# A change to a kernel

A Trainium2 kernel in Tile. Each change is traced through the code before it is run; then its result is given, and at the end why.

## The inputs

From the reference program:

~~~python
D_MODEL = 2048
BATCH = 1
SEQ = 256
DEPTH = 1
DEC_BATCH = 1
DEC_SEQ = 64
PAST_LEN = 128
CHUNK = 64
Q_BLOCK = 128
EPS = 1e-6
NEG = -1e30
N_BRANCH = 4
BRANCH_W = D_MODEL // 4
HEAD_D = 64
H_A = BRANCH_W // HEAD_D
H_B = BRANCH_W // HEAD_D
N_PREV_CHUNKS = 8
B_REACH = N_PREV_CHUNKS * CHUNK
REL_CLIP = 256
H_C = BRANCH_W // (2 * HEAD_D)
T5_BUCKETS = 32
T5_MAX_DIST = 512
H_D = BRANCH_W // HEAD_D
MLA_NOPE = 64
MLA_ROPE = 32
MLA_V = 64
Q_LORA = 3 * D_MODEL // 16
KV_LORA = D_MODEL // 16
ROPE_THETA = 10000.0
MLA_SCALE = (MLA_NOPE + MLA_ROPE) ** -0.5
IN_WIDTHS = (3 * BRANCH_W, 3 * BRANCH_W, 3 * BRANCH_W, Q_LORA + KV_LORA + MLA_ROPE,
             N_BRANCH * BRANCH_W, N_BRANCH * D_MODEL)
D_IN = sum(IN_WIDTHS)
SPLIT_POINTS = tuple(int(c) for c in np.cumsum(IN_WIDTHS)[:-1])
kernel_name = 'hybrid_streaming_encoder_step'
_first_inputs = setup_inputs
_narrow_inputs = setup_inputs
~~~

The reference program's inputs, by name, type and shape:

~~~text
x_prompt: float32 [1, 256, 2048]
x_sample: float32 [1, 64, 2048]
cache_sb_k: float32 [1, 1, 128, 8, 64]
cache_sb_v: float32 [1, 1, 128, 8, 64]
cache_band_k: float32 [1, 1, 128, 8, 64]
cache_band_v: float32 [1, 1, 128, 8, 64]
cache_diff_k: float32 [1, 1, 128, 4, 2, 64]
cache_diff_v: float32 [1, 1, 128, 4, 128]
cache_mla_ckv: float32 [1, 1, 128, 128]
cache_mla_krope: float32 [1, 1, 128, 32]
norm_pre: float32 [1, 2048]
norm_post: float32 [1, 2048]
w_in: float32 [1, 2048, 15392]
band_bias: float32 [1, 513, 8]
t5_table: float32 [32, 4]
diff_lambda: float32 [1, 4, 64]
diff_subln: float32 [1, 128]
mla_q_norm: float32 [1, 384]
mla_w_q_up: float32 [1, 384, 768]
mla_kv_norm: float32 [1, 128]
mla_w_kv_up: float32 [1, 128, 1024]
w_branch: float32 [1, 4, 512, 2048]
w_out: float32 [1, 2048, 2048]
~~~

## The kernel

This version passes the check below. Parts that the changes do not touch are left out, as marked.

~~~python
import math
from contextlib import ExitStack
import numpy as np
import concourse.bass as bass
import concourse.tile as tile
from concourse import mybir
from concourse._compat import with_exitstack
F32 = mybir.dt.float32
F32R = mybir.dt.float32r
AF = mybir.ActivationFunctionType
OP = mybir.AluOpType
AX = mybir.AxisListType
D = 2048
KC = D // 128
SP = 256
SS = 64
T = SP + SS
PAST = 128
EPS = 1e-6
NEG = -1e30
DIN = 15392
# ... lines 22 to 35 stand in the diff
    ce[:, C_MD:C_MD + 128] = i[:, None] < i[None, :]
    m = (i[:64, None] < i[None, :64]).astype(np.float32)
    ce[:64, C_MS:C_MS + 64] = m
    ce[:64, C_MS + 64:C_MS + 128] = m
    inv = np.float32(10000.0) ** (-np.arange(0, 32, 2, dtype=np.float32) / np.float32(32))
    pos = np.concatenate([np.arange(SP), PAST + np.arange(SS)]).astype(np.float32)
    ang = pos[None, :] * inv[:, None]
    cos, sin = np.cos(ang), np.sin(ang)
    for b in (0, 64):
        ce[b:b + 64, C_CS:C_CS + T] = np.concatenate([cos, cos, -sin, sin])
    rel = np.arange(384) - 255
    n = np.abs(rel)
    nf = np.maximum(n, 1).astype(np.float32)
    large = 8 + (np.log(nf / np.float32(8)) / np.float32(math.log(64.0)) * np.float32(8)).astype(np.int32)
    bucket = np.where(rel > 0, 16, 0) + np.where(n < 8, n, np.minimum(large, 15))
    ce[bucket, C_OH + np.arange(384)] = 1.0
    return cp, ce
@with_exitstack
def hybrid_streaming_kernel(ctx, tc, ins, outs):
    nc = tc.nc
    ctx.enter_context(tc.manual_schedule())
    PSUM = bass.MemoryType.PSUM
    def flat(ap, spec):
        return ap.rearrange(spec)
    x_p = flat(ins["x_prompt"], "b s d -> (b s) d")
    x_s = flat(ins["x_sample"], "b s d -> (b s) d")
# ... lines 62 to 64 left out
    w_qup = ins["w_qup"]
    w_kr = ins["w_kr"]
    w_kvup = flat(ins["mla_w_kv_up"], "l r e -> (l r) e")
    o_xp = flat(outs["xp"], "b s d -> (b s) d")
    o_xs = flat(outs["xs"], "b s d -> (b s) d")
    def rows(ap):
        names = "l b s" + "".join(" d%d" % i for i in range(len(ap.shape) - 3))
        tail = " ".join("d%d" % i for i in range(len(ap.shape) - 3))
        return ap.rearrange(f"{names} -> (l b s) ({tail})")
    O = {k: rows(v) for k, v in outs.items() if k not in ("xp", "xs")}
    CK = {"A": rows(ins["cache_sb_k"]), "B": rows(ins["cache_band_k"]), "C": rows(ins["cache_diff_k"])}
    CV = {"A": rows(ins["cache_sb_v"]), "B": rows(ins["cache_band_v"]), "C": rows(ins["cache_diff_v"])}
    c_ckv = rows(ins["cache_mla_ckv"])
    c_kr = rows(ins["cache_mla_krope"])
    OUTK = {"A": ("sb_k_p", "sb_k_s"), "B": ("band_k_p", "band_k_s"), "C": ("diff_k_p", "diff_k_s")}
    OUTV = {"A": ("sb_v_p", "sb_v_s"), "B": ("band_v_p", "band_v_s"), "C": ("diff_v_p", "diff_v_s")}
    cpool = ctx.enter_context(tc.tile_pool(name="cpool", bufs=1))
    wpool = ctx.enter_context(tc.tile_pool(name="wpool", bufs=1))
    xpool = ctx.enter_context(tc.tile_pool(name="xpool", bufs=1))
    sgpool = ctx.enter_context(tc.tile_pool(name="sgpool", bufs=1))
    dpool = ctx.enter_context(tc.tile_pool(name="dpool", bufs=1, space=bass.MemoryType.DRAM))
    psm = ctx.enter_context(tc.tile_pool(name="psm", bufs=2, space=PSUM))
    psa = ctx.enter_context(tc.tile_pool(name="psa", bufs=4, space=PSUM))
    def att():
        return psa.tile([128, 512], F32, name="att", tag="att", bufs=4)
# ... lines 90 to 113 stand in the diff
        r = rbc[rows, i:i + 1, cols]
        return r if n == 1 else r.to_broadcast([rows.stop - rows.start, n, w])
    def scaled(out, ps, n, i=0, rows=slice(0, 128), cols=slice(0, T)):
        nc.vector.tensor_tensor(out, ps, rb(n, i, rows, cols), op=OP.mult)
    NRAW, NHL = 4, 3
    units = []
    def std_unit(src, kn, cols, mm, post=None):
        units.append(dict(src=src, kn=kn, cols=cols, mm=mm, post=post))
    def emit_load(u):
        n = u["kn"] * u["cols"]
        raw = wpool.tile([128, 1024], F32, name="raw", tag="raw", bufs=NRAW)
        nc.sync.dma_start(raw[:, :n].rearrange("p (k c) -> p k c", k=u["kn"]),
                          u["src"].rearrange("(k p) c -> p k c", p=128))
        u["raw"] = raw
    def emit_split(u):
        n = u["kn"] * u["cols"]
        hi = wpool.tile([128, 1024], F32R, name="whi", tag="whi", bufs=NHL)
        raw = u["raw"][:, :n]
        if u.get("pack"):
            hl = hi.rearrange("p (k o c) -> p k o c", o=2, c=u["cols"])
            raw = raw.rearrange("p (k c) -> p k c", c=u["cols"])
            nc.scalar.activation(hl[:, :, 0, :], raw, AF.Copy)
# ... lines 136 to 145 left out
        nc.vector.tensor_tensor(l, raw, h.bitcast(F32), op=OP.subtract)
        u["hi"], u["lo"] = hi, lo
    def mm3(out, wh, wl, xh, xl, first, last):
        nc.tensor.matmul(out, wh, xh, start=first, stop=False)
        nc.tensor.matmul(out, wh, xl, start=False, stop=False)
        nc.tensor.matmul(out, wl, xh, start=False, stop=last)
    def group(wsrc, r0, c0, KN, xh, xl, post, x0=0, pers=4):
        box = {}
        def mk(j):
            def mm(u):
                if j == 0:
                    box["ps"] = psm.tile([128, 2, 512], F32, name="pm", tag="pm", bufs=2)
# ... lines 158 to 160 left out
                for kk in range(pers):
                    k = j * pers + kk
                    for m in range(2):
                        mm3(ps[:, m, :T], h[:, kk, m * 128:(m + 1) * 128], l[:, kk, m * 128:(m + 1) * 128],
                            xh()[:, x0 + k, :], xl()[:, x0 + k, :], k == 0, k == KN - 1)
            return mm
        for j in range(KN // pers):
            last = j == KN // pers - 1
            std_unit(wsrc[r0 + j * pers * 128:r0 + (j + 1) * pers * 128, c0:c0 + 256], pers, 256, mk(j),
                     (lambda: post(box["ps"])) if last else None)
    XH, XL = (lambda: xhi), (lambda: xlo)
# ... lines 172 to 184 stand in the diff
            except StopIteration:
                gens.remove(g)
    class Queue(list):
        def append(self, g):
            super().append([g, 0])
    light, heavy = Queue(), Queue()
    def defer(fn, n=2):
        later.append([slot[0] + n, fn])
    def run_background():
        for e in list(later):
            if e[0] <= slot[0]:
# ... lines 196 to 202 stand in the diff
        p1 = p1_ctx.enter_context(tc.tile_pool(name="p1", bufs=1))
# ... lines 204 to 210 stand in the diff
        R["tri"] = ce[:, C_TRI:C_TRI + 128]
        mdz = p1.tile([128, 256], F32, name="mdz")
        nc.gpsimd.memset(mdz, 0.0)
        nc.gpsimd.memset(mdz[0:64, 192:256], NEG)
# ... lines 215 to 217 left out
        nc.scalar.dma_start(sm[:, 0:3], ins["mla_q_norm"].rearrange("l (k p) -> p (l k)", p=128))
        nc.scalar.dma_start(sm[:, 3:4], ins["mla_kv_norm"].rearrange("l (k p) -> p (l k)", p=128))
        nc.scalar.dma_start(sm[:, 4:5], ins["diff_subln"].rearrange("l (k p) -> p (l k)", p=128))
        dl = ins["diff_lambda"].rearrange("l i d -> (l i d)")
# ... lines 222 to 226 left out
        nc.scalar.dma_start(tab[0:32, :], ins["t5_table"])
        R["tab"] = tab
        scr = dpool.tile([128, 12, 384], F32, name="scr")
        R["scr"] = scr
        bb = ins["bb"]
# ... lines 232 to 237 stand in the diff
        nc.vector.tensor_tensor(pr, lv[:, :, 0, :], lv[:, :, 1, :], op=OP.mult)
        nc.vector.tensor_reduce(sm[:, 8:10], pr, axis=AX.X, op=OP.add)
        nc.scalar.activation(sm[:, 10:12], sm[:, 8:10], AF.Exp)
        nc.vector.tensor_tensor(sm[:, 12:13], sm[:, 11:12], sm[:, 10:11], op=OP.subtract)
        nc.vector.tensor_scalar(sm[:, 13:14], sm[:, 12:13], -LAM_INIT, None, op0=OP.add)
        nc.vector.memset(sm[:, 14:15], 1.0)
        nc.vector.tensor_copy(sm[64:128, 14:15], sm[64:128, 13:14])
        nc.vector.tensor_scalar(sm[:, 15:16], sm[:, 4:5], 1.0 - LAM_INIT, None, op0=OP.mult)
        yield
        ps = att()
        nc.tensor.matmul(ps[0:4, :384], R["tab"], R["oh"], start=True, stop=True)
# ... lines 249 to 255 left out
    def toeplitz(dst, h, c0, n, r=128):
        s = R["scr"][0, h]
        nc.gpsimd.dma_start(dst, bass.AP(tensor=s.tensor, offset=s.offset + 127 + c0,
                                         ap=[[12 * 384 - 1, r], [1, n]]))
    def load_bias(heads):
        p1 = R["p1"]
# ... lines 262 to 272 left out
    def copy_on(i, out, in_):
        if i % 2 == 0:
            nc.vector.tensor_copy(out, in_)
        else:
            nc.scalar.activation(out, in_, AF.Copy)
# ... lines 278 to 294 left out
        for (blk, dst, src, kr) in (
                (0, (0, 256), 0, 128), (1, (128, 256), 256, 128)):
# ... lines 297 to 314 left out
    def gate_post(n, m0):
        def post(ps):
            s = R["p1"].tile([128, 2, T], F32, name="sg1", tag="sg1", bufs=1)
            scaled(s, ps[:, :, :T], 2)
            fresh = not done.get(("o", n, m0)) and not done.get(("o", n, m0 + 1))
            if fresh:
                nc.scalar.activation(gate[:, n, m0:m0 + 2, :], s, AF.Silu)
            else:
                nc.scalar.activation(s, s, AF.Silu)
            for i in range(2):
                m = m0 + i
                if done.get(("o", n, m)):
                    nc.vector.tensor_tensor(gate[:, n, m, :], gate[:, n, m, :], s[:, i, :], op=OP.mult)
                elif not fresh:
                    nc.vector.tensor_copy(gate[:, n, m, :], s[:, i, :])
                done[("g", n, m)] = True
        return post
    def transposes_pt(z):
        p1 = R["p1"]
        zt = p1.tile([128, 1024], F32, name="zt", tag="t1", bufs=2)
        for j in range(2):
            tp = att()
            for b in range(3):
                nc.tensor.transpose(tp[:, b * 128:(b + 1) * 128], z[:, j * 384 + b * 128:j * 384 + (b + 1) * 128], ident)
            copy_on(j, zt[:, j * 384:(j + 1) * 384], tp[:, :384])
        tp = att()
        nc.tensor.transpose(tp[:, 0:128], z[:, 832:960], ident)
        nc.tensor.transpose(tp[:, 128:256], z[:, 768:896], ident)
        copy_on(1, zt[:, 768:1024], tp[:, 0:256])
# ... lines 344 to 353 stand in the diff
        z = p1.tile([128, 1024], F32, name="z", tag="t0", bufs=2)
        mx = p1.tile([128, 16], F32, name="mx", tag="mx", bufs=4)
        st = p1.tile([128, 16], F32, name="st", tag="st", bufs=4)
        S = [att(), att()]
        SSp = att()
        if kind == "D":
# ... lines 360 to 366 left out
            scale = MLA_SCALE
        else:
# ... lines 369 to 373 left out
            scale = 1.0
        softmax_front(S, SSp, bias, bsamp, scale, z, mx, st)
        yield 1
        rs = st[:, 8:13]
        nc.vector.reciprocal(rs, st[:, 0:5])
# ... lines 379 to 397 left out
        tp = att()
# ... lines 399 to 401 left out
        tp = att()
# ... lines 403 to 414 left out
        nc.vector.tensor_tensor(oc[:, 0, 256:320], oc[:, 0, 256:320], o[:, 320:384], op=OP.add)
        nc.scalar.activation(oc[:, 1, :], oc[:, 0, :], AF.Square)
        yield 2
        ps = att()
        nc.tensor.matmul(ps[:, :T], ones, oc[:, 1, :], start=True, stop=True)
        rnorm(oc[:, 2, :], ps[:, :T], 128)
        yield
        nc.vector.scalar_tensor_tensor(oc[:, 0, :], oc[:, 0, :], sm[:, 15:16], oc[:, 2, :], op0=OP.mult, op1=OP.mult)
        put(n, 2 * hf + p, oc[:, 0, :])
    def rnorm(dst, ss, n):
        nc.scalar.activation(dst, ss, AF.Sqrt, bias=eps, scale=1.0 / n)
        nc.vector.reciprocal(dst, dst)
    def attn_stick(n, hf, p, q, k, v):
        p1 = R["p1"]
        t0 = p1.tile([128, 1024], F32, name="a0", tag="t0", bufs=2)
        t1 = p1.tile([128, 1024], F32, name="a1", tag="t1", bufs=2)
        t2 = p1.tile([128, 1024], F32, name="a2", tag="t2", bufs=2)
        S = [att(), att(), att()]
# ... lines 433 to 435 left out
                             start=True, stop=True)
        nc.tensor.matmul(S[2][:, 0:128], k[:, p, 320:448], qblk(q, p), start=True, stop=True)
        nc.tensor.matmul(S[2][:, 128:256], k[:, p, 256:384], qblk(q, p), start=True, stop=True)
        rg = ((0, 384), (384, 768), (768, 1024))
# ... lines 440 to 446 stand in the diff
        nc.vector.tensor_tensor(t2, t2, t0, op=OP.add)
        nc.vector.tensor_tensor(t1, t1, t0, op=OP.subtract)
        def mask(t):
            d = t[:, 0:768].rearrange("p (j b c) -> p j b c", j=2, b=3)[:, :, 0:3:2, :]
            md = R["ce"][:, C_MD:C_MD + 128].rearrange("p (j b c) -> p j b c", j=1, b=1).to_broadcast([128, 2, 2, 128])
            nc.vector.tensor_tensor(d, d, md, op=OP.mult)
            nc.vector.tensor_tensor(t[:, 896:1024], t[:, 896:1024], R["ce"][:, C_MS:C_MS + 128], op=OP.mult)
        mask(t2)
        yield 2
        L = [att(), att(), att()]
        tri = R["tri"]
        for j in range(2):
            a = j * 384
            nc.tensor.matmul(L[j][:, 0:256], tri, t2[:, a:a + 256], start=True, stop=False)
            nc.tensor.matmul(L[j][:, 128:256], ones, t2[:, a + 256:a + 384], start=False, stop=True)
            nc.tensor.matmul(L[j][:, 256:384], tri, t2[:, a + 256:a + 384], start=True, stop=True)
        nc.tensor.matmul(L[2][:, 0:128], tri, t2[:, 768:896], start=True, stop=False)
        nc.tensor.matmul(L[2][:, 0:128], ones, t2[:, 896:1024], start=False, stop=True)
        nc.tensor.matmul(L[2][:, 128:256], tri, t2[:, 896:1024], start=True, stop=True)
# ... lines 466 to 468 left out
        yield
        mask(t1)
        yield 2
        pv64(t1, v, p * 128, n, 2 * hf + p, False)
    def half_branch(kind, n, hf, col):
        H = {}
        def post_q(ps):
# ... lines 476 to 480 left out
            scaled(q[0:64, :, 0:320], ps[0:64, :, :T], 2, 1, h0)
            scaled(q[64:128, :, 384:640], ps[64:128, :, 0:256], 2, 1, h1, slice(0, 256))
            scaled(q[64:128, :, 320:384], ps[64:128, :, 256:320], 2, 1, h1, slice(256, 320))
            H["q"] = q
            kp = p1.tile([128, 256], F32, name="kp", tag="kp", bufs=2)
            nc.gpsimd.dma_start(kp, CK[kind][:, hf * 256:hf * 256 + 256])
            H["kp"] = kp
        def post_k(ps):
            p1 = R["p1"]
            k = p1.tile([128, 2, 448], F32, name="k", tag="k", bufs=5)
            H["k"] = k
            scaled(k[:, :, 0:320], ps[:, :, :T], 2)
# ... lines 493 to 507 stand in the diff
                r0 = 64 if kind == "B" else 0
                nc.sync.dma_start(O[OUTK[kind][1]][r0:r0 + 64, c0:c0 + 256], kst[0:64, 2, :])
            defer(store)
            yield
            tp = att()
            for p in range(2):
                nc.tensor.transpose(tp[:, p * 128:(p + 1) * 128], H["kp"][:, p * 128:(p + 1) * 128], ident)
            nc.scalar.activation(k[:, :, 320:448], tp[:, 0:256].rearrange("p (a c) -> p a c", a=2), AF.Copy)
# ... lines 516 to 522 stand in the diff
            nc.gpsimd.dma_start(v[:, 2, :], CV[kind][:, hf * 256:hf * 256 + 256])
# ... lines 524 to 537 stand in the diff
                r0 = 64 if kind == "B" else 0
                nc.sync.dma_start(O[OUTV[kind][1]][r0:r0 + 64, c0:c0 + 256], v[0:64, 3, :])
            defer(store)
            for p in range(2):
                if kind == "A":
                    heavy.append(attn_stick(n, hf, p, H["q"], H["k"], v))
                elif kind == "B":
# ... lines 545 to 553 stand in the diff
        M["qd"] = p1.tile([128, 3, T], F32, name="qd", tag="t0", bufs=2)
        M["kvd"] = p1.tile([128, 3, T], F32, name="kvd", tag="t1", bufs=2)
        scaled(M["kvd"][:, 0:1, :], ps[:, 1:2, :T], 1)
        scaled(M["qd"][:, 2:3, :], ps[:, 0:1, :T], 1)
        nc.scalar.activation(M["kvd"][:, 1, :], M["kvd"][:, 0, :], AF.Square)
        cs = p1.tile([128, 160], F32, name="ckvst", tag="lvst")
        nc.gpsimd.dma_start(cs[:, 0:128], c_ckv)
        nc.gpsimd.dma_start(cs[:, 128:160], c_kr)
        M["cs"] = cs
        M["kr"] = sgpool.tile([96, 448], F32, name="kr", tag="sg", bufs=4)
        light.append(kv_norm())
    def kv_norm():
        p1 = R["p1"]
        yield 2
        kvd = M["kvd"]
        ps = att()
        nc.tensor.matmul(ps[:, :T], ones, kvd[:, 1, :], start=True, stop=True)
        rnorm(kvd[:, 2, :], ps[:, :T], 128)
        nc.vector.scalar_tensor_tensor(kvd[:, 0, :], kvd[:, 0, :], R["sm"][:, 3:4], kvd[:, 2, :], op0=OP.mult, op1=OP.mult)
        M["ch"] = sgpool.tile([128, 448], F32R, name="ch", tag="sg", bufs=4)
        M["cl"] = sgpool.tile([128, 448], F32R, name="cl", tag="sg", bufs=4)
        nc.scalar.activation(M["ch"][:, 0:T], kvd[:, 0, :], AF.Copy)
        nc.vector.tensor_tensor(M["cl"][:, 0:T], kvd[:, 0, :], M["ch"][:, 0:T].bitcast(F32), op=OP.subtract)
        yield
        tp = att()
        nc.tensor.transpose(tp[:, 0:128], M["cs"][:, 0:128], ident)
        nc.tensor.transpose(tp[0:32, 128:256], M["cs"][:, 128:160], ident)
# ... lines 581 to 583 left out
        nc.vector.tensor_tensor(M["cl"][:, T:448], pc, M["ch"][:, T:448].bitcast(F32), op=OP.subtract)
        nc.vector.tensor_copy(M["kr"][64:96, T:448], tp[0:32, 128:256])
        yield
        tp = att()
# ... lines 588 to 597 left out
    def post_d0(ps):
        p1 = R["p1"]
        qd = M["qd"]
        scaled(qd[:, 0:2, :], ps[:, :, :T], 2)
        sq = p1.tile([128, 3, T], F32, name="sq", tag="t2", bufs=2)
# ... lines 603 to 605 left out
    def q_norm():
        p1 = R["p1"]
        yield 2
        qd, sq = M["qd"], M["sq"]
        ps = att()
# ... lines 611 to 614 left out
        M["qh"] = p1.tile([128, 3, T], F32R, name="qh", tag="t1", bufs=2)
        M["ql"] = p1.tile([128, 3, T], F32R, name="ql", tag="t2", bufs=2)
# ... lines 617 to 620 left out
        nc.vector.tensor_tensor(M["ql"], qd, M["qh"].bitcast(F32), op=OP.subtract)
    def krope_units():
        box = {}
        def mk(j):
            def mm(u):
                if j == 0:
                    box["ps"] = psm.tile([128, 2, 512], F32, name="pm", tag="pm", bufs=2)
# ... lines 628 to 633 left out
            return mm
        def post():
            p1, ps, ce, kr = R["p1"], box["ps"], R["ce"], M["kr"]
            ka = p1.tile([96, 2, T], F32, name="ka", tag="rt", bufs=1)
            nc.scalar.activation(ka[0:64, 0, :], ps[64:128, 0, :T], AF.Copy)
            nc.vector.tensor_tensor(ka[0:64, 0, :], ka[0:64, 0, :], ps[0:64, 0, :T], op=OP.add)
            nc.vector.tensor_tensor(ka[0:64, 0, :], ka[0:64, 0, :], rbc[0:64, 0, :], op=OP.mult)
            nc.vector.tensor_tensor(kr[64:96, 0:T], ka[0:32, 0, :], ce[0:32, C_CS:C_CS + T], op=OP.mult)
            nc.vector.tensor_tensor(ka[64:96, 1, :], ka[32:64, 0, :], ce[32:64, C_CS:C_CS + T], op=OP.mult)
            nc.vector.tensor_tensor(kr[64:96, 0:T], kr[64:96, 0:T], ka[64:96, 1, :], op=OP.add)
            light.append(prep())
        def prep():
# ... lines 646 to 652 stand in the diff
            ks = p1.tile([128, 3, 32], F32, name="krst", tag="krst")
            nc.vector.tensor_copy(ks[:, 0:2, :], tp[:, 0:64].rearrange("p (a c) -> p a c", a=2))
            nc.vector.tensor_copy(ks[0:64, 2, :], tp[0:64, 64:96])
            def store():
                nc.sync.dma_start(O["krope_p"].rearrange("(t p) c -> p t c", p=128), ks[:, 0:2, :])
                nc.sync.dma_start(O["krope_s"], ks[0:64, 2, :])
            defer(store)
# ... lines 660 to 692 stand in the diff
            h = u["hi"][:, :768].rearrange("p (k c) -> p k c", c=256)
            l = u["lo"][:, :768].rearrange("p (k c) -> p k c", c=256)
            ps = psm.tile([128, 2, 512], F32, name="pm", tag="pm", bufs=2)
            box["ps"] = ps
            for j in range(2):
                for k in range(3):
                    mm3(ps[:, j, :T], h[:, k, j * 128:(j + 1) * 128], l[:, k, j * 128:(j + 1) * 128],
                        M["qh"][:, k, :], M["ql"][:, k, :], k == 0, k == 2)
        def post():
            p1, ps, ce = R["p1"], box["ps"], R["ce"]
            if p % 2 == 0:
                M["q"] = p1.tile([96, 4, T], F32, name="qm", tag="q", bufs=3)
            q = M["q"]
            i = 2 * (p % 2)
            c = ce[64:96, C_CS:C_CS + T].rearrange("p (o c) -> p o c", o=1).to_broadcast([32, 2, T])
            s = ce[96:128, C_CS:C_CS + T].rearrange("p (o c) -> p o c", o=1).to_broadcast([32, 2, T])
            t = p1.tile([96, 2, T], F32, name="rt", tag="rt", bufs=1)
            nc.scalar.activation(q[0:64, i:i + 2, :], ps[0:64, :, :T], AF.Copy)
# ... lines 711 to 740 stand in the diff
    SG = {}
    def merge_post(n):
        def post(ps):
            s = sgpool.tile([128, 2, T], F32, name="sg", tag="sg", bufs=4)
            scaled(s, ps[:, :, :T], 2)
            nc.scalar.activation(s, s, AF.Sigmoid)
            SG[n] = s
        return post
    def open_phase2():
        while light or heavy or later:
            slot[0] += 1
# ... lines 752 to 754 left out
        P2["ghi"] = pool.tile([128, 16, T], F32R, name="ghi")
        P2["glo"] = pool.tile([128, 16, T], F32R, name="glo")
        P2["yhi"] = pool.tile([128, 16, T], F32R, name="yhi")
        P2["ylo"] = pool.tile([128, 16, T], F32R, name="ylo")
        P2["pool"] = pool
    def split_gated(n):
        def fn():
            g = gate[:, n]
            h, l = P2["ghi"][:, 4 * n:4 * n + 4, :], P2["glo"][:, 4 * n:4 * n + 4, :]
            for m in range(4):
                nc.scalar.activation(h[:, m], g[:, m], AF.Copy)
                nc.vector.tensor_tensor(l[:, m], g[:, m], h[:, m].bitcast(F32), op=OP.subtract)
        return fn
    def branch_post(i, n, dp):
        def post(ps):
            pool = P2["pool"]
            if i == 0:
                P2["acc"] = pool.tile([128, 2, T], F32, name="acc", tag="acc", bufs=2)
                nc.vector.tensor_tensor(P2["acc"], ps[:, :, :T], SG[n], op=OP.mult)
                return
            acc = P2["acc"]
            t = pool.tile([128, 2, T], F32, name="yt", tag="yt", bufs=2)
            nc.vector.tensor_tensor(t, ps[:, :, :T], SG[n], op=OP.mult)
            nc.vector.tensor_tensor(acc, acc, t, op=OP.add)
            if i == 3:
                yh, yl = P2["yhi"][:, 2 * dp:2 * dp + 2, :], P2["ylo"][:, 2 * dp:2 * dp + 2, :]
                nc.scalar.activation(yh, acc, AF.Copy)
                nc.vector.tensor_tensor(yl, acc, yh.bitcast(F32), op=OP.subtract)
        return post
    GH, GL = (lambda: P2["ghi"]), (lambda: P2["glo"])
    order = (3, 0, 1, 2)
    pre = {}
    for dp in range(8):
        def branch(i, n):
            group(w_br, n * 512, dp * 256, 4, GH, GL, branch_post(i, n, dp), x0=4 * n)
        if dp == 0:
            for n in order:
                win(COL_M + n * D, merge_post(n))
            base = len(units) - 4
            for i in range(4):
                pre[base + i] = ([open_phase2] if i == 0 else []) + [split_gated(order[i])]
            for i, n in enumerate(order):
                branch(i, n)
        else:
            for i, n in enumerate(order):
                win(COL_M + n * D + dp * 256, merge_post(n))
                branch(i, n)
    E = {}
# ... lines 803 to 814 stand in the diff
            yg = sgpool.tile([128, 2, T], F32, name="yg", tag="sg", bufs=4)
# ... lines 816 to 834 stand in the diff
                    yield
                    tr()
                light.append(gen())
        return post
    YH, YL = (lambda: P2["yhi"]), (lambda: P2["ylo"])
# ... lines 840 to 848 stand in the diff
        for k in range(4 * c, 4 * c + 4):
            tp = att()
            for t, n in TN:
                nc.tensor.transpose(tp[:, t * 128:t * 128 + n], xt[:n, t, k * 128:(k + 1) * 128], ident[:n, :n])
            nc.scalar.activation(xhi[:, k, :], tp[:, :T], AF.Copy, scale=npre[:, k:k + 1])
            nc.vector.scalar_tensor_tensor(xlo[:, k, :], tp[:, :T], npre[:, k:k + 1], xhi[:, k, :].bitcast(F32),
                                           op0=OP.mult, op1=OP.subtract)
    def x_stats():
        nc.scalar.activation(junk, xt[:, 0, :], AF.Square, accum_out=rstat[:, 0:1])
        nc.vector.scalar_tensor_tensor(junk[0:64], xt[0:64, 2, :], 1.0, xt[0:64, 2, :], op0=OP.mult, op1=OP.mult,
                                       accum_out=rstat[0:64, 2:3])
        nc.scalar.activation(junk, xt[:, 1, :], AF.Square, accum_out=rstat[:, 1:2])
        nc.scalar.activation(rstat[:, 3:5], rstat[:, 0:2], AF.Sqrt, bias=eps, scale=1.0 / D)
        nc.scalar.activation(rstat[0:64, 5:6], rstat[0:64, 2:3], AF.Sqrt, bias=eps[0:64], scale=1.0 / D)
        nc.vector.reciprocal(rstat[:, 3:5], rstat[:, 3:5])
        nc.vector.reciprocal(rstat[0:64, 5:6], rstat[0:64, 5:6])
    def x_rbc():
        tp = att()
        for t, n in TN:
            nc.tensor.transpose(tp[:, t * 128:t * 128 + n], rstat[:n, 3 + t:4 + t].to_broadcast([n, 128]), ident[:n, :n])
        nc.scalar.activation(rbc[:, 0, :], tp[:, :T], AF.Copy)
        nc.vector.tensor_scalar(rbc[:, 1, :], tp[:, :T], 0.125, None, op0=OP.mult)
        ppool_ctx.close()
        open_phase1()
        light.append(setup_small())
        nc.scalar.dma_start(O["band_k_s"][0:64, :], CK["B"][64:128, :])
# ... lines 875 to 881 stand in the diff
    for i, u in enumerate(units):
        slot[0] = i
        if i + NRAW - 1 < len(units):
            emit_load(units[i + NRAW - 1])
        for fn in pre.get(i, ()):
            fn()
        if i + AHEAD < len(units):
            emit_split(units[i + AHEAD])
        if i in before:
            before[i]()
# ... lines 892 to 918 stand in the diff
        "diff_lambda", "diff_subln", "mla_q_norm", "mla_kv_norm", "mla_w_kv_up", "w_branch", "w_out"]
_OUTS = [("xp", (1, SP, D)), ("xs", (1, SS, D)),
         ("sb_k_p", (1, 1, SP, 8, 64)), ("sb_v_p", (1, 1, SP, 8, 64)),
# ... lines 922 to 928 left out
def kernel(**inputs):
# ... lines 930 to 932 left out
    arrays = {n: np.ascontiguousarray(inputs[n]) for n in _INS}
    arrays["bb"] = np.ascontiguousarray(np.asarray(inputs["band_bias"])[0, 511:127:-1, :].T)
    wq = np.asarray(inputs["mla_w_q_up"])[0].reshape(384, 8, 96)
    arrays["w_qup"] = np.ascontiguousarray(np.concatenate([wq, wq[:, :, 80:96], wq[:, :, 64:80]], axis=2)).reshape(384, 1024)
    kr = np.asarray(inputs["w_in"])[0, :, COL_D + 512:COL_D + 544]
    arrays["w_kr"] = np.ascontiguousarray(np.concatenate([kr, kr[:, 16:32], kr[:, 0:16]], axis=1))
    arrays["cp"], arrays["ce"] = make_consts()
    feed, ins, outs = {}, {}, {}
    for n, a in arrays.items():
        feed[f"in_{n}"] = a
        ins[n] = nc.dram_tensor(f"in_{n}", a.shape, mybir.dt.from_np(a.dtype), kind="ExternalInput").ap()
    for n, s in _OUTS:
        outs[n] = nc.dram_tensor(f"out_{n}", s, F32, kind="ExternalOutput").ap()
# ... lines 946 to 949 left out
~~~

## The check

Each version is built for the chip and then run in the instruction-level simulator with its race detector on. The run must end, and the outputs must be finite and agree with the reference within bounds. A version can fail by a data race, a semaphore race, a deadlock, NaN or inf, wrong values, a read of memory that it has not written, or a refusal by the build. The simulator fills memory that was never written with NaN and refuses most reads of bytes that still belong to an earlier tile. Tile gives a tile its slot at its first write; tiles of one tag take their slots in the order in which the code first writes them, while other ready work may be reordered; a deadlock over slots is found when the kernel is built.

## Change 1, to the kernel above

~~~diff
--- before.py
+++ after.py
@@ -22,14 +22,12 @@
 COL_A, COL_B, COL_C, COL_D, COL_G, COL_M = 0, 1536, 3072, 4608, 5152, 7200
 MLA_SCALE = 96.0 ** -0.5
 LAM_INIT = 0.8 - 0.6 * math.exp(-0.0)
-C_ID, C_ONE = 0, 128
-NCP = 256
+NCP = 128
 C_TRI, C_MD, C_MS, C_CS, C_OH = 0, 128, 256, 384, 704
 NCE = 1088
 def make_consts():
     cp = np.zeros((128, NCP), np.float32)
-    cp[:, C_ID:C_ID + 128] = np.eye(128)
-    cp[:, C_ONE:C_ONE + 128] = 1.0
+    cp[:, 0:128] = np.eye(128)
     ce = np.zeros((128, NCE), np.float32)
     i = np.arange(128)
     ce[:, C_TRI:C_TRI + 128] = i[:, None] > i[None, :]
@@ -90,24 +88,25 @@
     ppool_ctx = ExitStack()
     ppool = ppool_ctx.enter_context(tc.tile_pool(name="ppool", bufs=1))
     xt = ppool.tile([128, 3, D], F32, name="xt")
-    for c in range(4):
+    ident = cpool.tile([128, NCP], F32, name="ident")
+    npre = cpool.tile([128, KC], F32, name="npre")
+    nc.sync.dma_start(ident, ins["cp"])
+    def load_x(c):
         cs = slice(c * 512, (c + 1) * 512)
-        nc.scalar.dma_start(xt[:, 0:2, cs], x_p[:, cs].rearrange("(t p) d -> p t d", p=128))
-        nc.scalar.dma_start(xt[0:64, 2, cs], x_s[:, cs])
-        if c == 0:
-            cst = cpool.tile([128, NCP], F32, name="cst")
-            nc.scalar.dma_start(cst, ins["cp"])
-            npre = cpool.tile([128, KC], F32, name="npre")
-            nc.scalar.dma_start(npre, ins["norm_pre"].rearrange("l (k p) -> p (l k)", p=128))
+        nc.sync.dma_start(xt[:, 0:2, cs], x_p[:, cs].rearrange("(t p) d -> p t d", p=128))
+        nc.sync.dma_start(xt[0:64, 2, cs], x_s[:, cs])
+    load_x(0)
+    nc.scalar.dma_start(npre, ins["norm_pre"].rearrange("l (k p) -> p (l k)", p=128))
     npost = cpool.tile([128, KC], F32, name="npost")
     nc.scalar.dma_start(npost, ins["norm_post"].rearrange("l (k p) -> p (l k)", p=128))
     eps = cpool.tile([128, 1], F32, name="eps")
     nc.gpsimd.memset(eps, EPS)
-    ident = cst[:, C_ID:C_ID + 128]
-    ones = cst[:, C_ONE:C_ONE + 128]
+    ones = cpool.tile([128, 128], F32, name="ones")
+    nc.gpsimd.memset(ones, 1.0)
     xhi = xpool.tile([128, KC, T], F32R, name="xhi", tag="xhi")
     xlo = xpool.tile([128, KC, T], F32R, name="xlo", tag="xlo")
     gate = xpool.tile([128, 4, 4, T], F32, name="gate", tag="gate")
+    rstat = cpool.tile([128, 8], F32, name="rstat")
     rbc = cpool.tile([128, 2, T], F32, name="rbc")
     def rb(n, i=0, rows=slice(0, 128), cols=slice(0, T)):
         w = cols.stop - cols.start
@@ -172,13 +171,14 @@
     def win(c0, post):
         group(w_in, 0, c0, KC, XH, XL, post)
     later = []
-    MAXH = 2
+    MAXH, STEPS = 2, 1
     slot = [0]
-    def step(gens, lim=None):
-        act = gens if lim is None else gens[:lim]
-        for g in list(act):
-            if g[1] > slot[0]:
+    def step(gens, active=None, steps=None):
+        n = 0
+        for g in list(gens if active is None else gens[:active]):
+            if g[1] > slot[0] or (steps and n == steps):
                 continue
+            n += 1
             try:
                 w = next(g[0])
                 g[1] = slot[0] + (w or 1)
@@ -196,7 +196,7 @@
                 later.remove(e)
                 e[1]()
         step(light)
-        step(heavy, MAXH)
+        step(heavy, 1 if slot[0] <= M["last_q"] else MAXH, STEPS)
     R = {}
     p1_ctx = ExitStack()
     def open_phase1():
@@ -204,7 +204,7 @@
         R["p1"] = p1
         ce = p1.tile([128, C_OH], F32, name="ce")
         nc.scalar.dma_start(ce, ins["ce"][:, 0:C_OH])
-        oh = p1.tile([128, 384], F32, name="oh", tag="t2", bufs=2)
+        oh = p1.tile([128, 384], F32, name="oh", tag="sg1", bufs=1)
         nc.scalar.dma_start(oh, ins["ce"][:, C_OH:NCE])
         R["oh"] = oh
         R["ce"] = ce
@@ -232,6 +232,7 @@
         nc.scalar.dma_start(scr[:, 0:8, :], bass.AP(tensor=bb.tensor, offset=bb.offset,
                                                     ap=[[0, 128], [384, 8], [1, 384]]))
     def setup_small():
+        yield 6
         sm, p1 = R["sm"], R["p1"]
         lv = R["lv"].rearrange("p (a b d) -> p a b d", a=2, b=2)
         pr = p1.tile([128, 2, 64], F32, name="lvp", tag="lvp")
@@ -344,10 +345,11 @@
         return zt
     def attn_softmax(kind, n, hf, p, q, k, v, bias_heads=None):
         p1 = R["p1"]
+        if kind == "D":
+            yield 2
         if bias_heads is not None:
             bp, bsamp = load_bias(bias_heads)
             bias = [bp[:, 0], bp[:, 1 if len(bias_heads) > 1 else 0]]
-            yield
         else:
             bias = [R["mdz"]] * 2
             bsamp = R["mdz"][:, 0:192]
@@ -440,7 +442,7 @@
         for s, (a, b) in zip(S, rg):
             nc.scalar.activation(t0[:, a:b], s[:, :b - a], AF.Abs)
             nc.vector.tensor_scalar(t1[:, a:b], s[:, :b - a], 0.0, None, op0=OP.min)
-            nc.vector.tensor_scalar(t2[:, a:b], s[:, :b - a], 0.0, None, op0=OP.max)
+            nc.scalar.activation(t2[:, a:b], s[:, :b - a], AF.Relu)
         nc.scalar.activation(t0, t0, AF.Exp, scale=-1.0)
         nc.scalar.activation(t0, t0, AF.Ln, bias=1.0)
         yield
@@ -493,15 +495,18 @@
             light.append(k_prep())
         def k_prep():
             p1, k = R["p1"], H["k"]
-            yield
+            yield 2
             kst = p1.tile([128, 3, 256], F32, name="kst", tag="kst", bufs=1)
+            tp = att()
+            for b in range(2):
+                for p in range(2):
+                    nc.tensor.transpose(tp[:, b * 256 + p * 128:b * 256 + p * 128 + 128], k[:, p, b * 128:(b + 1) * 128],
+                                        ident)
+            ts = att()
             for p in range(2):
-                tp = att()
-                for b in range(2):
-                    nc.tensor.transpose(tp[:, b * 128:(b + 1) * 128], k[:, p, b * 128:(b + 1) * 128], ident)
-                nc.tensor.transpose(tp[0:64, 256:384], k[:, p, 256:320], ident)
-                nc.vector.tensor_copy(kst[:, 0:2, p * 128:(p + 1) * 128], tp[:, 0:256].rearrange("p (a c) -> p a c", a=2))
-                nc.vector.tensor_copy(kst[0:64, 2, p * 128:(p + 1) * 128], tp[0:64, 256:384])
+                nc.tensor.transpose(ts[0:64, p * 128:(p + 1) * 128], k[:, p, 256:320], ident)
+            nc.vector.tensor_copy(kst[:, 0:2, :], tp.rearrange("p (a c) -> p a c", a=2))
+            nc.scalar.activation(kst[0:64, 2, :], ts[0:64, 0:256], AF.Copy)
             c0 = hf * 256
             def store():
                 nc.sync.dma_start(O[OUTK[kind][0]][:, c0:c0 + 256].rearrange("(t p) c -> p t c", p=128), kst[:, 0:2, :])
@@ -516,7 +521,7 @@
         def post_v(ps):
             p1 = R["p1"]
             vt = p1.tile([128, 2, T], F32, name="vt", tag="vt", bufs=1)
-            scaled(vt, ps[:, :, :T], 2)
+            nc.scalar.activation(vt, ps[:, :, :T], AF.Copy)
             v = p1.tile([128, 4, 256], F32, name="v", tag="v", bufs=3)
             H["v"] = v
             nc.gpsimd.memset(v[64:128, 3, :], 0.0)
@@ -524,14 +529,18 @@
             light.append(v_prep(vt))
         def v_prep(vt):
             v = H["v"]
-            yield
+            yield 2
+            tp = att()
+            for b in range(2):
+                for p in range(2):
+                    nc.tensor.transpose(tp[:, b * 256 + p * 128:b * 256 + p * 128 + 128], vt[:, p, b * 128:(b + 1) * 128],
+                                        ident)
+            ts = att()
             for p in range(2):
-                tp = att()
-                for b in range(2):
-                    nc.tensor.transpose(tp[:, b * 128:(b + 1) * 128], vt[:, p, b * 128:(b + 1) * 128], ident)
-                nc.tensor.transpose(tp[0:64, 256:384], vt[:, p, 256:320], ident)
-                nc.vector.tensor_copy(v[:, 0:2, p * 128:(p + 1) * 128], tp[:, 0:256].rearrange("p (a c) -> p a c", a=2))
-                nc.vector.tensor_copy(v[0:64, 3, p * 128:(p + 1) * 128], tp[0:64, 256:384])
+                nc.tensor.transpose(ts[0:64, p * 128:(p + 1) * 128], vt[:, p, 256:320], ident)
+            for b in range(2):
+                nc.scalar.activation(v[:, b, :], tp[:, b * 256:(b + 1) * 256], AF.Copy, scale=rstat[:, 3 + b:4 + b])
+            nc.scalar.activation(v[0:64, 3, :], ts[0:64, 0:256], AF.Copy, scale=rstat[0:64, 5:6])
             c0 = hf * 256
             def store():
                 nc.sync.dma_start(O[OUTV[kind][0]][:, c0:c0 + 256].rearrange("(t p) c -> p t c", p=128), v[:, 0:2, :])
@@ -545,9 +554,8 @@
                     heavy.append(attn_softmax("B", n, hf, p, H["q"], H["k"], v, [4 * hf + 2 * p, 4 * hf + 2 * p + 1]))
                 else:
                     heavy.append(attn_softmax("C", n, hf, p, H["q"], H["k"], v, [8 + 2 * hf + p]))
-        win(col + hf * 256, post_q)
-        win(col + 512 + hf * 256, post_k)
-        win(col + 1024 + hf * 256, post_v)
+        return [lambda: win(col + hf * 256, post_q), lambda: win(col + 512 + hf * 256, post_k),
+                lambda: win(col + 1024 + hf * 256, post_v)]
     M = {}
     def post_d1(ps):
         p1 = R["p1"]
@@ -646,7 +654,7 @@
             p1 = R["p1"]
             yield 2
             tp = att()
-            idn = cst[64:96, C_ID + 64:C_ID + 96]
+            idn = ident[64:96, 64:96]
             for b in range(2):
                 nc.tensor.transpose(tp[:, b * 32:(b + 1) * 32], M["kr"][64:96, b * 128:(b + 1) * 128], idn)
             nc.tensor.transpose(tp[0:64, 64:96], M["kr"][64:96, 256:320], idn)
@@ -660,33 +668,35 @@
         for j in range(2):
             units.append(dict(src=w_kr[j * 1024:(j + 1) * 1024, :], kn=8, cols=64, mm=mk(j),
                               post=post if j == 1 else None, pack=True))
-    def kv_unit():
+    def kv_unit(hf):
         def mm(u):
             p1 = R["p1"]
             h, l = u["hi"], u["lo"]
             ch, cl = M["ch"], M["cl"]
-            M["k"] = []
-            for p in range(0, 4, 2):
-                ps = psm.tile([128, 2, 512], F32, name="pm", tag="pm", bufs=2)
-                for i in range(2):
-                    a = (p + i) * 128
-                    mm3(ps[:, i, :448], h[:, a:a + 128], l[:, a:a + 128], ch, cl, True, True)
-                for i in range(2):
-                    k = p1.tile([96, 2, 448], F32, name="kd", tag="k", bufs=5)
-                    M["k"].append(k)
-                    nc.vector.tensor_copy(k[0:64, 0, :], ps[0:64, i, :448])
-                    nc.scalar.activation(k[0:64, 1, :], ps[64:128, i, :448], AF.Copy)
-                    nc.gpsimd.tensor_copy(k[64:96],
-                                          M["kr"][64:96].rearrange("p (o c) -> p o c", o=1).to_broadcast([32, 2, 448]))
-            M["v"] = [p1.tile([128, 4, 256], F32, name="v", tag="v", bufs=3) for _ in range(2)]
-            for v in M["v"]:
-                nc.gpsimd.memset(v[64:128, 3, :], 0.0)
-            for t, (a, n, blk) in enumerate(((0, 128, 0), (128, 128, 1), (256, 64, 3), (320, 128, 2))):
-                ps = att()
-                mm3(ps[:n, :], ch[:, a:a + n], cl[:, a:a + n], h[:, 512:], l[:, 512:], True, True)
-                for i in range(2):
-                    copy_on(i + t, M["v"][i][:n, blk, :], ps[:n, i * 256:(i + 1) * 256])
-        units.append(dict(src=w_kvup, kn=1, cols=1024, mm=mm, post=None, perm=True))
+            ps = psm.tile([128, 2, 512], F32, name="pm", tag="pm", bufs=2)
+            for i in range(2):
+                a = i * 128
+                mm3(ps[:, i, :448], h[:, a:a + 128], l[:, a:a + 128], ch, cl, True, True)
+            v = p1.tile([128, 4, 256], F32, name="v", tag="v", bufs=3)
+            M["v", hf] = v
+            nc.gpsimd.memset(v[64:128, 3, :], 0.0)
+            pv = [att(), att()]
+            TT = ((0, 128, 0), (128, 128, 1), (320, 128, 2), (256, 64, 3))
+            for t, (a, n, blk) in enumerate(TT):
+                mm3(pv[t // 2][:n, (t % 2) * 256:(t % 2) * 256 + 256], ch[:, a:a + n], cl[:, a:a + n], h[:, 256:512],
+                    l[:, 256:512], True, True)
+            nc.scalar.activation(v[:, 0:2, :], pv[0].rearrange("p (a c) -> p a c", a=2), AF.Copy)
+            for i in range(2):
+                k = p1.tile([96, 2, 448], F32, name="kd", tag="k", bufs=5)
+                M["k", 2 * hf + i] = k
+                nc.vector.tensor_copy(k[0:64, 0, :], ps[0:64, i, :448])
+                nc.scalar.activation(k[0:64, 1, :], ps[64:128, i, :448], AF.Copy)
+            nc.vector.tensor_copy(v[:, 2, :], pv[1][:, 0:256])
+            nc.vector.tensor_copy(v[0:64, 3, :], pv[1][0:64, 256:512])
+            for i in range(2):
+                nc.vector.tensor_copy(M["k", 2 * hf + i][64:96],
+                                      M["kr"][64:96].rearrange("p (o c) -> p o c", o=1).to_broadcast([32, 2, 448]))
+        units.append(dict(src=w_kvup[:, hf * 512:(hf + 1) * 512], kn=1, cols=512, mm=mm, post=None, perm=True))
     def q_unit(p):
         box = {}
         def mm(u):
@@ -711,30 +721,40 @@
             nc.vector.tensor_tensor(q[64:96, i:i + 2, :], ps[64:96, :, :T], c, op=OP.mult)
             nc.vector.tensor_tensor(t[64:96], ps[96:128, :, :T], s, op=OP.mult)
             nc.vector.tensor_tensor(q[64:96, i:i + 2, :], q[64:96, i:i + 2, :], t[64:96], op=OP.add)
-            heavy.append(attn_softmax("D", 3, p // 2, p % 2, q, M["k"][p], M["v"][p // 2]))
+            heavy.append(attn_softmax("D", 3, p // 2, p % 2, q, M["k", p], M["v", p // 2]))
         units.append(dict(src=w_qup[:, p * 256:(p + 1) * 256], kn=3, cols=256, mm=mm, post=post))
     win(COL_D + 256, post_d1)
     win(COL_D, post_d0)
     krope_units()
-    nA = len(units)
-    half_branch("A", 0, 0, COL_A)
-    tail = units[nA + 6:]
-    del units[nA + 6:]
-    kv_unit()
-    for p in range(4):
-        q_unit(p)
-    units.extend(tail)
-    half_branch("A", 0, 1, COL_A)
-    for hf in range(2):
-        half_branch("B", 1, hf, COL_B)
-    for n in (3, 0):
-        for m in range(2):
-            win(COL_G + n * 512 + m * 256, gate_post(n, 2 * m))
-    for hf in range(2):
-        half_branch("C", 2, hf, COL_C)
-    for n in (1, 2):
-        for m in range(2):
-            win(COL_G + n * 512 + m * 256, gate_post(n, 2 * m))
+    def gates(n, m):
+        win(COL_G + n * 512 + m * 256, gate_post(n, 2 * m))
+    aq, ak, av = half_branch("A", 0, 0, COL_A)
+    aq()
+    kv_unit(0)
+    ak()
+    kv_unit(1)
+    q_unit(0)
+    av()
+    q_unit(1)
+    gates(3, 0)
+    q_unit(2)
+    gates(3, 1)
+    q_unit(3)
+    M["last_q"] = len(units)
+    for f in half_branch("A", 0, 1, COL_A) + half_branch("B", 1, 0, COL_B):
+        f()
+    gates(0, 0)
+    for f in half_branch("B", 1, 1, COL_B):
+        f()
+    gates(0, 1)
+    for f in half_branch("C", 2, 0, COL_C):
+        f()
+    gates(1, 0)
+    for f in half_branch("C", 2, 1, COL_C):
+        f()
+    gates(1, 1)
+    for m in range(2):
+        gates(2, m)
     n_phase1 = len(units)
     P2 = {}
     p2_ctx = ExitStack()
@@ -803,12 +823,14 @@
     def open_phase3():
         ytp = xpool.tile([128, 2, D], F32, name="ytp", tag="xhi")
         xrp = xpool.tile([128, 2, D], F32, name="xrp", tag="xlo")
-        gs = xpool.tile([64, 2, D], F32, name="gs", tag="gate")
-        E["y"] = [ytp[:, 0], ytp[:, 1], gs[:, 0]]
-        E["x"] = [xrp[:, 0], xrp[:, 1], gs[:, 1]]
+        gs = xpool.tile([128, 2, 1024], F32, name="gs", tag="gate")
+        E["y"], E["ys"] = ytp, gs[:, 0]
+        E["x"], E["xs"] = xrp, gs[:, 1]
         nc.sync.dma_start(xrp, x_p.rearrange("(t p) d -> p t d", p=128))
-        nc.sync.dma_start(gs[:, 1], x_s)
-        E["acc"] = P2["pool"].tile([128, 2, T], F32, name="sacc", tag="sacc")
+        for h in range(2):
+            nc.sync.dma_start(gs[64 * h:64 * h + 64, 1], x_s[:, h * 1024:(h + 1) * 1024])
+        E["acc"] = P2["pool"].tile([128, T], F32, name="sacc", tag="sacc")
+        E["fin"] = P2["pool"].tile([128, 8], F32, name="fin", tag="fin")
     def out_post(g):
         def post(ps):
             pool = P2["pool"]
@@ -816,19 +838,26 @@
             sq = pool.tile([128, 2, T], F32, name="ysq", tag="yt", bufs=2)
             for i in range(2):
                 nc.vector.tensor_scalar(yg[:, i, :], ps[:, i, :T], npost[:, 2 * g + i:2 * g + i + 1], None, op0=OP.mult)
+            nc.scalar.activation(sq, ps[:, :, :T], AF.Square)
             if g == 0:
-                nc.scalar.activation(E["acc"], ps[:, :, :T], AF.Square)
+                nc.vector.tensor_tensor(E["acc"], sq[:, 0, :], sq[:, 1, :], op=OP.add)
             else:
-                nc.scalar.activation(sq, ps[:, :, :T], AF.Square)
-                nc.vector.tensor_tensor(E["acc"], E["acc"], sq, op=OP.add)
+                for i in range(2):
+                    nc.vector.tensor_tensor(E["acc"], E["acc"], sq[:, i, :], op=OP.add)
+            if g == 6:
+                nc.scalar.activation(E["fin"][:, 6:7], eps, AF.Sqrt)
             def tr():
+                e = 2 * g
+                for t in range(2):
+                    tp = att()
+                    for i in range(2):
+                        nc.tensor.transpose(tp[:, i * 128:(i + 1) * 128], yg[:, i, t * 128:(t + 1) * 128], ident)
+                    nc.scalar.activation(E["y"][:, t, e * 128:(e + 2) * 128], tp[:, 0:256], AF.Copy)
+                tp = att()
                 for i in range(2):
-                    e = 2 * g + i
-                    for t in range(3):
-                        n = 128 if t < 2 else 64
-                        tp = att()
-                        nc.tensor.transpose(tp[:n, 0:128], yg[:, i, t * 128:t * 128 + n], ident)
-                        copy_on(t, E["y"][t][:, e * 128:(e + 1) * 128], tp[:n, 0:128])
+                    nc.tensor.transpose(tp[0:64, i * 128:(i + 1) * 128], yg[:, i, 256:320], ident)
+                r, c = (0, e) if e < 8 else (64, e - 8)
+                nc.scalar.activation(E["ys"][r:r + 64, c * 128:(c + 2) * 128], tp[0:64, 0:256], AF.Copy)
             E["tr"] = tr
             if g < 7:
                 def gen():
@@ -840,9 +869,12 @@
     pre[len(units)] = [open_phase3]
     for g in range(8):
         group(w_out, 0, g * 256, KC, YH, YL, out_post(g))
-    for i in range(NRAW - 1):
-        emit_load(units[i])
-    rstat = cpool.tile([128, 8], F32, name="rstat")
+    emit_load(units[0])
+    load_x(1)
+    emit_load(units[1])
+    load_x(2)
+    load_x(3)
+    emit_load(units[2])
     junk = ppool.tile([128, D], F32, name="junk")
     TN = ((0, 128), (1, 128), (2, 64))
     def x_chunk(c):
@@ -875,7 +907,8 @@
         nc.scalar.dma_start(O["band_v_s"][0:64, :], CV["B"][64:128, :])
     x_chunk(0)
     before = {0: lambda: x_chunk(1), 1: lambda: x_chunk(2), 2: lambda: x_chunk(3), 3: x_stats}
-    after = {3: x_rbc}
+    after = {5: x_rbc}
+    late_post = {3: 5}
     AHEAD = 2
     for i in range(AHEAD):
         emit_split(units[i])
@@ -892,27 +925,33 @@
         u["mm"](u)
         if i in after:
             after[i]()
-        if u["post"]:
+        if u["post"] and i not in late_post:
             u["post"]()
+        for j, at in late_post.items():
+            if at == i:
+                units[j]["post"]()
         run_background()
     E["tr"]()
-    fin = P2["pool"].tile([128, 8], F32, name="fin")
-    sqa = E["acc"]
-    nc.vector.tensor_tensor(sqa[:, 0, :], sqa[:, 0, :], sqa[:, 1, :], op=OP.add)
-    for t in range(3):
-        n = 128 if t < 2 else 64
-        ps = att()
-        nc.tensor.matmul(ps[:n, 0:2], sqa[:, 0, t * 128:t * 128 + n], ones[:, 0:2], start=True, stop=True)
-        nc.scalar.activation(fin[:n, t:t + 1], ps[:n, 0:1], AF.Sqrt, bias=eps[:n], scale=1.0 / D)
-        nc.vector.reciprocal(fin[:n, t:t + 1], fin[:n, t:t + 1])
-    for t in range(3):
-        n = 128 if t < 2 else 64
-        dst = o_xp[t * 128:(t + 1) * 128, :] if t < 2 else o_xs
+    fin, acc = E["fin"], E["acc"]
+    ps = att()
+    for t in range(2):
+        nc.tensor.matmul(ps[:, 2 * t:2 * t + 2], acc[:, t * 128:(t + 1) * 128], ones[:, 0:2], start=True, stop=True)
+    for h in range(2):
+        nc.tensor.matmul(ps[64 * h:64 * h + 64, 4:6], acc[:, 256:320], ones[:, 0:2], start=True, stop=True)
+    nc.scalar.activation(fin[:, 0:6], ps[:, 0:6], AF.Sqrt, bias=eps, scale=1.0 / D)
+    nc.vector.reciprocal(fin[:, 0:6], fin[:, 0:6])
+    for t in range(2):
         for c in range(2):
             a, b = c * 1024, (c + 1) * 1024
-            y, xr = E["y"][t][:n, a:b], E["x"][t][:n, a:b]
-            nc.vector.scalar_tensor_tensor(y, y, fin[:n, t:t + 1], xr, op0=OP.mult, op1=OP.add)
-            nc.sync.dma_start(dst[:, a:b], y)
+            y = E["y"][:, t, a:b]
+            nc.vector.scalar_tensor_tensor(y, y, fin[:, 2 * t:2 * t + 1], E["x"][:, t, a:b], op0=OP.mult, op1=OP.add)
+            nc.sync.dma_start(o_xp[t * 128:(t + 1) * 128, a:b], y)
+    for c in range(2):
+        a, b = c * 512, (c + 1) * 512
+        y = E["ys"][:, a:b]
+        nc.vector.scalar_tensor_tensor(y, y, fin[:, 4:5], E["xs"][:, a:b], op0=OP.mult, op1=OP.add)
+        for h in range(2):
+            nc.sync.dma_start(o_xs[:, h * 1024 + a:h * 1024 + b], y[64 * h:64 * h + 64])
     p2_ctx.close()
 _INS = ["x_prompt", "x_sample", "cache_sb_k", "cache_sb_v", "cache_band_k", "cache_band_v", "cache_diff_k",
         "cache_diff_v", "cache_mla_ckv", "cache_mla_krope", "norm_pre", "norm_post", "w_in", "t5_table",
~~~

### Trace

1. Hunks in order.
- Constants: `NCP` 256 to 128; `cp` holds only the identity.
- Head: `cst` becomes `ident`, plus memset `ones`; `load_x(c)` on the sync queue; `rstat` allocated earlier in `cpool`.
- `step`, `run_background`: `active`, `STEPS=1`, limit 1 until `M["last_q"]`.
- `oh` moves from tag `t2` to `sg1`; `setup_small` gains `yield 6`.
- `attn_softmax`: a yield for D, none after `load_bias`; `attn_stick`: Relu on ACT.
- `k_prep`, `post_v`, `v_prep`: two `att` tiles, and scaling by `rstat`.
- `half_branch` returns lambdas; `kv_unit(hf)`; `idn`; new unit order.
- Phase 3: `gs` [128,2,1024], `acc` [128,T], `fin`, new `tr`.
- Loads interleaved; `x_rbc` and the post of unit 3 move to slot 5; new tail.

2. Head. Does every reader of x follow a write? `load_x(0)` stands at the head; `load_x(1)` to `load_x(3)` stand before `x_chunk(0)`. `x_chunk(c)` reads columns 512c to 512c+511, which are the slice `cs`. Block 2 is read only at `[:n]`, n=64. `ident` is [128,128] and DMAed whole; `ones` is memset whole. `idn = ident[64:96, 64:96]` equals the old slice `C_ID+64:C_ID+96` because `C_ID` was 0. The two tiles together have the old 256 columns, so space does not grow.

3. Delayed post. Unit 3's post is skipped at slot 3 and runs at slot 5 after `after[5]`, so `rbc` and `R["p1"]` exist. `pm` has two slots: units 0-3 hold one, 4-7 the other. The third `pm` comes at unit 8, after both posts (slots 5 and 7). `post_d0` at 7 needs `M["qd"]`, made at 5. `xt` is last read by `x_stats` before unit 3's matmuls, so `ppool_ctx.close()` in slot 5 precedes no later x access.

4. Unit numbers: D 0-7, krope 8-9, A0 q 10-13, kv0 14, A0 k 15-18, kv1 19, q0 20, A0 v 21-24, q1 25, gates 26-29, q2 30, gates 31-34, q3 35; `last_q`=36. Then A1 36-47, B0 48-59, gates 60-63, B1 64-75, gates 76-79, C0 80-91, gates 92-95, C1 96-107, gates to 119.
`kv_norm` starts at slot 5, resumes at 7, 8, 9. `ch`, `cl` and `kr[64:96, T:448]` are thus written by 8; `kr[64:96, 0:T]` in the post of 9; all before 14. `q_norm` resumes at 9, well before q0 at 20.

5. `oh` and `setup_small`. The generator is appended at 5, yields 6, runs at 11 and 12. Does `sg1` with one buffer block? The first gate tile of `sg1` is written at slot 29, after the `matmul(ps[0:4, :384], R["tab"], R["oh"]...)` of 12. Leaving `oh` in `t2` would have met `sq` and `ql` as second and third tiles; the move removes that. The bias table is first needed for B, after slot 59.

6. Tag `lvst`. `cs` is first written at slot 5 with `tag="lvst"` and read by the PE at 8. If `lv` had that tag with one buffer, `cs` would wait for its read, now at 11, behind the DVE read of `tp` at 8; that would be a cycle. The allocation of `lv` is in left-out lines 222 to 226, so the printed code does not show it. This stays an open risk, not a finding.

7. Tags `t0`, `t1`, `t2`, two slots each. `qh` holds one `t1` and `ql` one `t2` until q3's matmuls at 35. Heavy work starts at 20 with the limit at one generator while `slot[0] <= 36`, so each takes at most the other slot. The limit becomes 2 at 37, after 35. The earlier `kvd`, `qd`, `sq` are finished by about slot 10.

8. Tags `k` (5), `v` (3), `q` (3). k: two at 14, one at 18, two at 19; the sixth at 43. D0 starts at 20 and D1 after 25; A0 follows. By 43 some of the first `k` tiles are due for release: there are 23 slots with one step each, although some yields are hidden. v: 14, 19, 24, then 47; q: 13, 20, 30, then 39. D0 and D1 free the first `v`, and q0's `q`, before those. Later appends come about every 12 to 16 slots against two generators of roughly five steps, so demand stays behind supply. Phase 2 drains the rest.

9. `kv_unit(hf)`. The slice is 512 columns, four heads; `h[:, 0:256]` feeds two K pairs and `h[:, 256:512]` the V. Whether `perm` follows `cols` is in left-out lines 136 to 145. `M["k", 2*hf+i]` gives keys 0 to 3, and `q_unit(p)` reads `M["k", p]`, `M["v", p // 2]`; p=2 at slot 30 follows kv1 at 19. In PSUM, two products share a bank of `pv`, in columns 0:256 and 256:512. The second `start=True` clears bits, not data, as the Trainium skill's PSUM page states, and the first sum is already complete. Rows 64:128 of block 3 are never read from PSUM: `pv[1][0:64, 256:512]`. They are memset in `v`. `k[64:96]` is now copied by DVE at the same partitions and the same [32,2,448] shape.

10. `k_prep` and `v_prep`. Column `b*256 + p*128` ends at 512 for b=p=1, and `(a c)` with a=2 gives c=256, matching `kst[:, 0:2, :]`. V is unscaled in `vt` and, after transposition, tokens lie on partitions. So `rstat[:, 3+b]` is the right inverse RMS for block b and `rstat[0:64, 5:6]` for the sample. Both are written by `x_stats`; `rbc[0]` was their transpose. `vt` has one buffer: written at 24, read at 26, next written at 47. Each `att` pair is consumed in its own step, so four slots suffice.

11. Heavy step counting. `n` counts only resumed generators; with `steps` None the light queue is unrestricted. If the first generator waits, `continue` lets the second step. Finished generators are removed from the live list while a copy is iterated. Closed.

12. Relu on `S` equals max with 0. The removed yield after `load_bias` loses no wait, since Tile derives dependencies on the bias tile.

13. Phase 3. `gs` needs 8 KiB in a 20 KiB `gate` slot. For g=3, e=6 writes columns 768:1024 of rows 0:64; for g=4, c=0 goes to rows 64:128; g=7 ends at 1024. All of `ys` and `ytp` is written, the last by `E["tr"]()`. `xs` is loaded in matching halves. `acc` sums both halves of `sq`, starting at g=0.

14. Tail. Columns 0:4 receive two products on all partitions; columns 4:6 receive rows 0:64 and 64:128. Output starts 0 and 64 are legal column tiles by the Trainium skill's TensorE page. Thus every element of `ps[:, 0:6]` is written before the Sqrt, and `fin` columns 0, 2 and 4 are used. The early Sqrt writes only column 6. The sample stores use `h*1024+a`, matching the packing.

15. Weighing. No printed line gives a wrong index, an unwritten read or a slot cycle. The riskiest new access is `qh` sharing `t1` with the earlier D attention, closed by `1 if slot[0] <= M["last_q"] else MAXH`. Remaining doubt lies in the hidden owner of `lvst` (a deadlock if it is `lv`) and the hidden `perm` split. The forecast is a pass.

Verdict before the run: it passes the check (chance of passing: 69 in 100).

### Result

The version passed the check.

## Why change 1 passed

A near version deadlocked:

~~~text
DeadlockException: Deadlock detected!
Tile v_2132 (needed by I-2133, InstMemset from kernel.py::527) is waiting for a slot of tag 'v' (without tag= or offset=, a tile's tag is its name) of pool 'p1' (bufs=3); all of that tag's slots are held by v_1152, v_762, v_925.
Tile zt_1463 (needed by I-1473, InstActivation from kernel.py::278) is waiting for a slot of tag 't1' of pool 'p1' (bufs=2); all of that tag's slots are held by a1_1410, qh_617.
Tile raw_1601 (needed by I-1602, InstDMACopy from kernel.py::124) is waiting for a slot of tag 'raw' (without tag= or offset=, a tile's tag is its name) of pool 'wpool' (bufs=4); all of that tag's slots are held by raw_1432, raw_1478, raw_1512, raw_1552.
[cut]
~~~

From that version to this one:

~~~diff
--- before.py
+++ after.py
@@ -197,5 +197,5 @@
                 e[1]()
         step(light)
-        step(heavy, MAXH, STEPS)
+        step(heavy, 1 if slot[0] <= M["last_q"] else MAXH, STEPS)
     R = {}
     p1_ctx = ExitStack()
@@ -741,4 +741,5 @@
     gates(3, 1)
     q_unit(3)
+    M["last_q"] = len(units)
     for f in half_branch("A", 0, 1, COL_A) + half_branch("B", 1, 0, COL_B):
         f()
~~~

The easiest place to break was tag `t1` of pool `p1`, which has two slots. `M["qh"]` holds one of them until the last `q_unit` has run its matmuls. Heavy work starts while those units are still queued.

The passing version has `step(heavy, 1 if slot[0] <= M["last_q"] else MAXH, STEPS)`, and `M["last_q"] = len(units)` stands after `q_unit(3)`, so it is 36. Up to slot 36 only the first heavy generator may step, and the next is admitted when that one ends. On the printed lines, one generator's `a1` or `zt` therefore shares the tag with `qh`.

The near version differs only there: `step(heavy, MAXH, STEPS)` kept two generators in progress. The message shows the outcome: `zt_1463` waits on `t1`, held by `a1_1410` and `qh_617`. Behind it stand the later splits, which the last q unit needs before `qh` can be released, and likely the ACT work that lets `a1` finish. The waits of `raw_1601` and `v_2132` are likely consequences.

The rule on slots and on deadlock at build comes from the check and the message.

On a chip. No chip run of this version is shown, and a pass in the simulator leaves that open.

The trace in hindsight. The forecast was right. Step 7 decided it: `qh` and `ql` hold slots until unit 35, and the limit rises only at 37. Step 15 named the line that the near version lacks.

Step 8 is false in "23 slots with one step each": D0 steps at 20 and yields 2, so with one active generator slot 21 has no heavy step. Its conclusion about `k` was still borne out.

Step 7's "at most the other slot" rests partly on left-out attention lines. Step 6's `lvst` doubt and step 9's `perm` doubt rested on left-out lines too. The pass settles for this build that neither breaks the check.

To carry over. When interleaved generators share a tag with a tile held across later units, count that tile plus, for each generator in progress, the tiles of that tag that it holds at once against `bufs`, and check that the limit lasts until the held tile's final reader.
